# A change to a kernel

A Trainium2 kernel in Tile for eight cores. Each change is traced through the code before it is run; then its result is given, and at the end why.

## The inputs

From the reference program:

~~~python
D_MODEL = 1024
BATCH = 1
SEQ = 256
DEPTH = 2
GRID_W = 64
CTX_LEN = 256
N_HEADS = 16
QK_NOPE = 64
QK_ROPE = 32
ROPE_FREQS = QK_ROPE // 4
V_HEAD = 64
Q_LORA = 256
KV_LORA = 128
ROPE_THETA = 10000.0
ATTN_DIM = N_HEADS * V_HEAD
SM_SCALE = (QK_NOPE + QK_ROPE) ** -0.5
Q_BLOCK = 128
F_GROUPS = 4
F_GROUP_DIM = 128
FOURIER_DIM = F_GROUPS * F_GROUP_DIM
OFF_KV = Q_LORA
OFF_KR = OFF_KV + KV_LORA
OFF_F = OFF_KR + QK_ROPE
OFF_G = OFF_F + FOURIER_DIM
IN_COLS = OFF_G + 2 * D_MODEL
D_FF = 2816
N_EXPERTS = 8
TOP_K = 2
D_FF_EXPERT = 3584
N_DENSE = (DEPTH + 1) // 2
N_MOE = DEPTH // 2
ALPHA = (2 * DEPTH) ** 0.25
BETA = (8 * DEPTH) ** -0.25
LN_EPS = 1e-6
RMS_EPS = 1e-6
kernel_name = "hybrid_mla_fnet_moe_diffusion_block"
_drawn_inputs = setup_float32
def setup_float32(seed: int = 0) -> dict:
    key = jax.random.key(0)
    ks = jax.random.split(key, 32)
    def nrm(k, shape, scale):
        return jax.random.normal(k, shape, jnp.float32) * scale
    D = D_MODEL
    return {
        "x": nrm(ks[0], (BATCH, SEQ, D), 1.0),
        "c": nrm(ks[1], (BATCH, D), 1.0),
        "ctx": nrm(ks[2], (BATCH, CTX_LEN, D), 1.0),
        "c_ctx": nrm(ks[3], (D,), 1.0),
        "w_mod": nrm(ks[4], (DEPTH, D, 6 * D), 0.5 * D ** -0.5),
        "b_mod": nrm(ks[5], (DEPTH, 6 * D), 0.02),
        "w_in": nrm(ks[6], (DEPTH, D, IN_COLS), D ** -0.5),
        "g_q": 1.0 + nrm(ks[7], (DEPTH, Q_LORA), 0.02),
        "w_uq": nrm(ks[8], (DEPTH, Q_LORA, N_HEADS * (QK_NOPE + QK_ROPE)), Q_LORA ** -0.5),
        "g_kv": 1.0 + nrm(ks[9], (DEPTH, KV_LORA), 0.02),
        "w_uk": nrm(ks[10], (DEPTH, KV_LORA, N_HEADS * QK_NOPE), KV_LORA ** -0.5),
        "w_uv": nrm(ks[11], (DEPTH, KV_LORA, N_HEADS * V_HEAD), BETA * KV_LORA ** -0.5),
        "w_ao": nrm(ks[12], (DEPTH, ATTN_DIM, D), ATTN_DIM ** -0.5),
        "w_fo": nrm(ks[13], (DEPTH, FOURIER_DIM, D), BETA * FOURIER_DIM ** -0.5),
        "w_out": nrm(ks[14], (DEPTH, D, D), BETA * D ** -0.5),
        "ln1_g": 1.0 + nrm(ks[15], (DEPTH, D), 0.02),
        "ln1_b": nrm(ks[16], (DEPTH, D), 0.02),
        "ln2_g": 1.0 + nrm(ks[17], (DEPTH, D), 0.02),
        "ln2_b": nrm(ks[18], (DEPTH, D), 0.02),
        "w_ff_gate": nrm(ks[19], (N_DENSE, D, D_FF), D ** -0.5),
        "w_ff_up": nrm(ks[20], (N_DENSE, D, D_FF), BETA * D ** -0.5),
        "w_ff_down": nrm(ks[21], (N_DENSE, D_FF, D), BETA * D_FF ** -0.5),
        "w_router": nrm(ks[22], (N_MOE, D, N_EXPERTS), D ** -0.5),
        "b_router": nrm(ks[23], (N_MOE, N_EXPERTS), 0.01),
        "w_e_gate": nrm(ks[24], (N_MOE, N_EXPERTS, D, D_FF_EXPERT), D ** -0.5),
        "w_e_up": nrm(ks[25], (N_MOE, N_EXPERTS, D, D_FF_EXPERT), BETA * D ** -0.5),
        "w_e_down": nrm(ks[26], (N_MOE, N_EXPERTS, D_FF_EXPERT, D), BETA * D_FF_EXPERT ** -0.5),
    }
def setup_float32(seed=0):
    import zlib
    import numpy as np
    out = dict(_drawn_inputs(seed))
    spreads = {}
    factors = {'ctx': 8.0,
     'c_ctx': 8.0,
     'b_mod': 8.0,
     'g_q': 8.0,
     'w_uq': 8.0,
     'g_kv': 8.0,
     'w_uk': 8.0,
     'w_uv': 6.343,
     'w_ao': 6.248,
     'b_router': 57.254}
    for name, (base, spread) in spreads.items():
        noise = np.random.default_rng([zlib.crc32(name.encode()), seed]).standard_normal(out[name].shape)
        drawn = base * np.exp(spread * noise) if base else spread * noise
        out[name] = __import__('jax').numpy.asarray(drawn.astype(out[name].dtype))
    for name, factor in factors.items():
        out[name] = (out[name] * factor).astype(out[name].dtype)
    return out
def setup_inputs():
    return {k: jnp.asarray(v).astype(jnp.bfloat16) for k, v in setup_float32(0).items()}
~~~

## The kernel

This version passes the check below. Parts that the changes do not touch are left out, as marked.

~~~python
import numpy as np
import concourse.bass as bass
from concourse import mybir
CORES = ("core_a", "core_b", "hbm")
BF = mybir.dt.bfloat16
F16 = mybir.dt.float16
F32 = mybir.dt.float32
ALU = mybir.AluOpType
ACTF = mybir.ActivationFunctionType
AX = mybir.AxisListType
D = 1024
ALPHA = 4 ** 0.25
SM = 96 ** -0.5
EPS = 1e-6
GROUPS = [list(range(8))]
def input_shard_spec():
    return {
        "x": (None, CORES, None),
        "ctx": (None, CORES, None),
        "w_mod": (None, None, CORES),
        "w_uq": (None, None, CORES),
        "w_uk": (None, None, CORES),
        "w_uv": (None, None, CORES),
        "w_ff_gate": (None, None, CORES),
        "w_ff_up": (None, None, CORES),
        "w_ff_down": (None, CORES, None),
        "w_e_gate": (None, None, None, CORES),
        "w_e_up": (None, None, None, CORES),
        "w_e_down": (None, None, CORES, None),
    }
def _rope_tables():
    n = np.arange(256)
    pos = np.stack([n // 64, n % 64], 1).astype(np.float64)
    inv = 1.0 / (10000.0 ** (np.arange(8) / 8.0))
    ang = pos[:, :, None] * inv
    cos, sin = np.cos(ang), np.sin(ang)
    tab = np.zeros((128, 8, 2, 32), np.float32)
    tab[64:96] = 1.0
    for a in range(2):
        for h in range(2):
            for f in range(8):
                row = a * 16 + h * 8 + f
                tab[64 + row, :, 0, :] = cos[:, a, f].reshape(8, 32)
                tab[96 + row, :, 0, :] = (sin if h else -sin)[:, a, f].reshape(8, 32)
    return tab.reshape(128, 512)
def _dft_tables():
    n = np.arange(256)
    ang = 2 * np.pi * np.outer(n, n) / 256
    t = np.concatenate([np.cos(ang), np.sin(ang)], 1) / 16.0
    t = t.reshape(8, 32, 512).transpose(1, 0, 2)
    seq = np.concatenate([t, t], 0).astype(np.float16)
    d = np.arange(128)
    ang = 2 * np.pi * np.outer(d, d) / 128
    cd = np.stack([np.cos(ang), -np.sin(ang)], 0) / np.sqrt(128.0)
    cd = cd.reshape(2, 2, 64, 128).transpose(2, 1, 0, 3)
    return seq.reshape(64, 8 * 512), np.ascontiguousarray(cd).reshape(64, 512).astype(np.float16)
def kernel(tc, ins, outs):
    nc = tc.nc
    V, S, G, PE, SP = nc.vector, nc.scalar, nc.gpsimd, nc.tensor, nc.sync
    out = outs[0]
    rope_d = nc.inline_tensor(_rope_tables(), name="rope_tab")
    seq_np, cd_np = _dft_tables()
    seq_d = nc.inline_tensor(seq_np, name="seq_tab")
    cd_d = nc.inline_tensor(cd_np, name="cd_tab")
    id16_d = nc.inline_tensor(np.eye(128, dtype=np.float16), name="id16_tab")
    with tc.sbuf_pool(name="cst", bufs=1) as cp, tc.sbuf_pool(name="ring", bufs=10) as rp, \
            tc.sbuf_pool(name="wk", bufs=1) as wp, tc.psum_pool(name="ps", bufs=8) as pp, \
            tc.tile_pool(name="dr", bufs=1, space=bass.MemoryType.DRAM) as dp:
        def ps(name="ps"):
            return pp.tile([128, 512], F32, tag="b", name=name)
        shared = {"hr1": "hr", "part": "hr", "acc": "prt", "part1": "hr", "prt1": "cmr", "LR": "prt", "X2": "X0", "X3": "X1", "xo": "X0",
                  "h16b": "h16", "acte": "pT0", "ats1": "ats0", "atr1": "atr0", "dg": "LAT"}
        for n_ in ("sq", "xn", "h32", "ulo", "krf", "z", "m1", "th", "p32", "rt0", "rt1", "ot"):
            shared[n_] = "f2k"
        nbufs = {"f2k": 8, "pT0": 2}
        def wt(shape, dt, name, bufs=1):
            tag = shared.get(name, name)
            return wp.tile(shape, dt, name=name, tag=tag, bufs=nbufs.get(tag, bufs))
        cr = cp.tile([16, 128], BF, name="cr")
        SP.dma_start(out=cr[0:8, :], in_=ins["c"][0].rearrange("(k p) -> k p", p=128))
        SP.dma_start(out=cr[8:16, :], in_=ins["c_ctx"].rearrange("(k p) -> k p", p=128))
        xin = cp.tile([64, D], BF, name="xin")
        SP.dma_start(out=xin[0:32, :], in_=ins["x"][0])
        SP.dma_start(out=xin[32:64, :], in_=ins["ctx"][0])
        id16 = cp.tile([128, 128], F16, name="id16")
        S.dma_start(out=id16[:], in_=id16_d[:, :])
        idb = cp.tile([128, 128], BF, name="idb")
        V.tensor_copy(out=idb[:], in_=id16[:])
        vr = []
        for l in range(2):
            t = cp.tile([96, 128], BF, name=f"vr{l}")
            S.dma_start(out=t[0:48, :], in_=ins["b_mod"][l].rearrange("(k p) -> k p", p=128))
            for j, nm in enumerate(["ln1_g", "ln1_b", "ln2_g", "ln2_b"]):
                S.dma_start(out=t[48 + 8 * j:56 + 8 * j, :], in_=ins[nm][l].rearrange("(k p) -> k p", p=128))
            S.dma_start(out=t[80:82, :], in_=ins["g_q"][l].rearrange("(k p) -> k p", p=128))
            S.dma_start(out=t[82:83, :], in_=ins["g_kv"][l].rearrange("(k p) -> k p", p=128))
            vr.append(t)
        pend = []
        def wdma(out, in_):
            d = SP.dma_start(out=out, in_=in_)
            if len(pend) >= 3:
                tc.add_manual_dep(d.ins, pend[-3].ins.name,
                                  mybir.DependencyInfo(mybir.DependencyClass.Sync, mybir.DependencyReason.DATA), reason="depth")
            pend.append(d)
        def ring(name):
            return rp.tile([128, 4096], BF, tag="ring", name=name)
        class Halves:
            def __init__(self, name, src, ncol, k=8):
                self.t = []
                s_ = src.rearrange("(k p) c -> p k c", p=128)
                for i in range(0, k, 4):
                    t = ring(f"{name}{i}")[:, 0:4 * ncol].rearrange("p (k c) -> p k c", k=4)
                    for j in range(0, 4, 2):
                        wdma(out=t[:, j:j + 2, :], in_=s_[:, i + j:i + j + 2, :])
                    self.t.append(t)
            def __getitem__(self, key):
                _, k, c = key
                return self.t[k // 4][:, k % 4, c]
        def load_mod(l):
            return Halves(f"wm{l}", ins["w_mod"][l], 768)
        def load_layer(l):
            w = {}
            win = ins["w_in"][l]
            w["a"] = Halves(f"wa{l}", win[:, 0:928], 928)
            uqr = wp.tile([128, 2, 192], BF, tag="uqr", name=f"uqr{l}")
            wdma(out=uqr[:], in_=ins["w_uq"][l].rearrange("(k p) c -> p k c", p=128))
            ukr = wp.tile([128, 2, 128], BF, tag="ukr", name=f"ukr{l}")
            wdma(out=ukr[:, 0, :], in_=ins["w_uk"][l])
            wdma(out=ukr[:, 1, :], in_=ins["w_uv"][l])
            w["uqr"], w["ukr"] = uqr, ukr
            w["ga"] = Halves(f"ga{l}", win[:, 928:1952], 1024)
            w["gf"] = Halves(f"gf{l}", win[:, 1952:2976], 1024)
            w["fo"] = Halves(f"fo{l}", ins["w_fo"][l], 1024, k=4)
            w["ao"] = Halves(f"ao{l}", ins["w_ao"][l], 1024)
            w["out"] = Halves(f"ou{l}", ins["w_out"][l], 1024)
            return w
        class Pair:
            def __init__(self, name, srcs, n):
                self.t = []
                for i in range(2):
                    t = ring(f"{name}{i}")[:, 0:8 * n].rearrange("p (k g c) -> p k g c", k=4, g=2)
                    for g, s_ in enumerate(srcs):
                        wdma(out=t[:, :, g, :], in_=s_.rearrange("(k p) c -> p k c", p=128)[:, 4 * i:4 * i + 4, :])
                    self.t.append(t)
            def __getitem__(self, key):
                _, k, g, c = key
                return self.t[k // 4][:, k % 4, g, c]
        wm = [load_mod(0), None]
        W0 = load_layer(0)
        wm[1] = load_mod(1)
        ffw = Pair("ffw", [ins["w_ff_gate"][0], ins["w_ff_up"][0]], 352)
        ffd = ring("ffd")[:, 0:3 * 1024].rearrange("p (k c) -> p k c", k=3)
        wdma(out=ffd[:, 0:2, :], in_=ins["w_ff_down"][0][0:256].rearrange("(k p) c -> p k c", p=128))
        wdma(out=ffd[0:96, 2, :], in_=ins["w_ff_down"][0][256:352])
        tab = cp.tile([128, 2048], F32, name="tab")
        rope = tab[:, 0:512]
        S.dma_start(out=rope[64:128, :], in_=rope_d[64:128, :])
        seqt = tab[0:64, :].bitcast(F16).rearrange("p (r n) -> p r n", r=8)
        S.dma_start(out=seqt, in_=seq_d[:, :].rearrange("p (r n) -> p r n", r=8))
        cdt = cp.tile([64, 2, 2, 128], F16, name="cdt")
        S.dma_start(out=cdt[:], in_=cd_d[:, :].rearrange("p (j c n) -> p j c n", j=2, c=2))
        ones = cp.tile([128, 3, 1], F32, name="ones")
        mhalf = cp.tile([128, 2], F32, name="mhalf")
        V.memset(mhalf[:], -0.5)
        onef = cp.tile([64, 128], F32, name="onef")
        V.memset(onef[:], 1.0)
        idf = cp.tile([64, 64], F32, name="idf")
        V.tensor_copy(out=idf[:], in_=id16[0:64, 0:64])
        V.memset(ones[:, 0, :], 1.0 / 1024)
        V.memset(ones[:, 1, :], 1.0 / 256)
        V.memset(ones[:, 2, :], 1.0 / 128)
        vpad = []
        for hl in range(2):
            row = []
            for h in range(2):
                t = cp.tile([128, 4, 128], F16, name=f"vp{hl}{h}")
                G.memset(t[:], 0.0)
                row.append(t)
            vpad.append(row)
        krw = cp.tile([128, 8, 128], BF, name="krw")
        G.memset(krw[:], 0.0)
        ukp = cp.tile([128, 2, 128], BF, name="ukp")
        G.memset(ukp[:], 0.0)
        uq = cp.tile([128, 2, 2, 128], BF, name="uq")
        vt = []
        for l in range(2):
            p_ = pp.tile([128, 1024], BF, tag="b", name="vtp")
            PE.transpose(p_[:, 0:83], vr[l][0:83, :], idb[0:83, 0:83])
            t = cp.tile([128, 83], F32, name=f"vt{l}")
            V.tensor_copy(out=t[:], in_=p_[:, 0:83])
            vt.append(t)
        p_ = pp.tile([128, 1024], BF, tag="b", name="ctp")
        PE.transpose(p_[:, 0:16], cr[:, :], idb[0:16, 0:16])
        ct = cp.tile([128, 2, 8], F32, name="ct")
        V.tensor_copy(out=ct[:], in_=p_[:, 0:16].rearrange("p (x k) -> p x k", x=2))
        cth = cp.tile([128, 2, 8], F32, name="cth")
        S.activation(out=cth[:], in_=ct[:], func=ACTF.Tanh, scale=0.5)
        V.scalar_tensor_tensor(out=ct[:], in0=cth[:], scalar=1.0, in1=ct[:], op0=ALU.add, op1=ALU.mult)
        V.tensor_scalar(out=ct[:], in0=ct[:], scalar1=0.5, scalar2=None, op0=ALU.mult)
        sc = cp.tile([128, 2, 2, 8], F16, name="sc")
        V.tensor_copy(out=sc[:, 0], in_=ct[:])
        V.tensor_tensor(out=sc[:, 1], in0=ct[:], in1=sc[:, 0], op=ALU.subtract)
        scv = sc[:].rearrange("p h x k -> p (h x) k")
        mod = [None, None]
        def do_mod(l):
            p_ = ps("modp")
            for m in range(6):
                for k in range(8):
                    PE.matmul(p_[:, 4 * m:4 * m + 4], lhsT=wm[l][:, k, 128 * m:128 * m + 128], rhs=scv[:, :, k],
                              start=k == 0, stop=k == 7)
            pv = p_[:, 0:24].rearrange("p (m h x) -> p m h x", m=6, h=2)
            own = wt([128, 6, 2], F32, f"modo{l}")
            tmp = wt([128, 6, 2], F32, f"modt{l}")
            V.tensor_copy(out=tmp[:], in_=pv[:, :, 1, :])
            V.tensor_tensor(out=own[:], in0=pv[:, :, 0, :], in1=tmp[:], op=ALU.add)
            allm = wt([128, 8, 12], F32, f"moda{l}")
            exchange(allm[:], own[:].rearrange("p m x -> p (m x)"), repeat="R p f -> S p R f")
            md = cp.tile([128, 6, 8, 2], F32, name=f"mod{l}")
            V.tensor_tensor(out=md[:].rearrange("p c k x -> p (c k) x"),
                            in0=allm[:].rearrange("p r (m x) -> p (r m) x", x=2),
                            in1=vt[l][:, 0:48].unsqueeze(2).broadcast_to([128, 48, 2]), op=ALU.add)
            for ci in (1, 4):
                V.tensor_scalar(out=md[:, ci], in0=md[:, ci], scalar1=1.0, scalar2=None, op0=ALU.add)
            for ci in (2, 5):
                V.tensor_scalar(out=md[:, ci], in0=md[:, ci], scalar1=0.5, scalar2=None, op0=ALU.mult)
            mod[l] = md
        def exchange(dst, src, repeat=None, rearrange=None):
            with tc.collective(replica_groups=GROUPS, shared_outs=[dst], sems=1) as cc:
                (recv,) = cc.sems
                kw = {"repeat": repeat} if repeat else {"rearrange": rearrange}
                inc = cc.remote_dma_broadcast_einops(dst, src, remote_sem=recv, **kw)
                cc.wait_inc(recv, inc, acquire=[dst])
        def modbc(l, ci, nx):
            return mod[l][:, ci, :, 0:nx].unsqueeze(3).broadcast_to([128, 8, nx, 32])
        def v4(ap, nx):
            return ap.rearrange("p k (x i) -> p k x i", x=nx)
        def vbc(l, off, T):
            return vt[l][:, off:off + 8].unsqueeze(2).broadcast_to([128, 8, T])
        def bcast_rows(cols, T):
            n = len(cols)
            dg = wt([64, 2, 64], F32, "dgl", bufs=2)
            for i, c in enumerate(cols):
                V.tensor_scalar(out=dg[0:T, i, 0:T], in0=idf[0:T, 0:T], scalar1=c, scalar2=None, op0=ALU.mult)
            p_ = ps("bc")
            o = p_[:, 0:n * T].rearrange("p (n t) -> p n t", n=n)
            PE.matmul(o, lhsT=onef[0:T, :], rhs=dg[0:T, 0:n, 0:T], start=True, stop=True)
            return o
        def ln(z, T, nm):
            sq = wt([128, 8, 64], F32, "sq")[:, :, 0:T]
            S.activation(out=sq, in_=z, func=ACTF.Square)
            p_ = ps("lnp")
            for k in range(8):
                PE.matmul(p_[0:T, 0:1], lhsT=z[:, k, :], rhs=ones[:, 0, 0:1], start=k == 0, stop=k == 7)
            for k in range(8):
                PE.matmul(p_[0:T, 1:2], lhsT=sq[:, k, :], rhs=ones[:, 0, 0:1], start=k == 0, stop=k == 7)
            st = wt([64, 4], F32, "lnst", bufs=2)
            V.tensor_copy(out=st[0:T, 0:1], in_=p_[0:T, 0:1])
            V.tensor_tensor(out=st[0:T, 1:2], in0=st[0:T, 0:1], in1=st[0:T, 0:1], op=ALU.mult)
            V.scalar_tensor_tensor(out=st[0:T, 1:2], in0=p_[0:T, 1:2], scalar=EPS, in1=st[0:T, 1:2], op0=ALU.add, op1=ALU.subtract)
            G.tensor_tensor(out=st[0:T, 2:3], in0=st[0:T, 1:2], in1=mhalf[0:T, 0:1], op=ALU.pow)
            V.tensor_tensor(out=st[0:T, 3:4], in0=st[0:T, 0:1], in1=st[0:T, 2:3], op=ALU.mult)
            bc = bcast_rows([st[0:T, 2:3], st[0:T, 3:4]], T)
            xn = wt([128, 8, 64], F32, "xn", bufs=2)[:, :, 0:T]
            V.tensor_tensor(out=xn, in0=z, in1=bc[:, 0, :].unsqueeze(1).broadcast_to([128, 8, T]), op=ALU.mult)
            V.tensor_tensor(out=xn, in0=xn, in1=bc[:, 1, :].unsqueeze(1).broadcast_to([128, 8, T]), op=ALU.subtract)
            return xn
        def modulate(xn, l, csc, csh, nx):
            T = 32 * nx
            h = wt([128, 8, 64], F32, "h32", bufs=2)[:, :, 0:T]
            V.tensor_tensor(out=v4(h, nx), in0=v4(xn, nx), in1=modbc(l, csc, nx), op=ALU.mult)
            V.tensor_tensor(out=v4(h, nx), in0=v4(h, nx), in1=modbc(l, csh, nx), op=ALU.add)
            return h
        def affine(xn, l, og, T, nm):
            x_ = wt([128, 8, 64], F32, nm)[:, :, 0:T]
            V.tensor_tensor(out=x_, in0=xn, in1=vbc(l, og, T), op=ALU.mult)
            V.tensor_tensor(out=x_, in0=x_, in1=vbc(l, og + 8, T), op=ALU.add)
            return x_
        p_ = pp.tile([128, 1024], BF, tag="b", name="xtp")
        for k in range(8):
            PE.transpose(p_[:, 64 * k:64 * k + 64], xin[:, 128 * k:128 * k + 128], idb[0:64, 0:64])
        X = wt([128, 8, 64], F32, "X0")
        V.tensor_copy(out=X[:], in_=p_[:, 0:512].rearrange("p (k t) -> p k t", k=8))
        X = X[:]
        xn0 = ln(X, 64, "l0")
        do_mod(0)
        def layer_mixer(l, X, xn, W):
            last = l == 1
            nx = 1 if last else 2
            T = 32 * nx
            NT = 256 * nx
# ... lines 291 to 331 left out
            LAT = wt([128, 2, 4, 64], F16, "LAT")
            S.copy(out=LAT[:, 0], in_=L32[:])
            V.tensor_tensor(out=LAT[:, 1], in0=L32[:], in1=LAT[:, 0], op=ALU.subtract)
            LR = wt([128, 8, 2, 4, 64], F16, "LR")
# ... lines 336 to 342 left out
            U = wt([64, 512], F16, "U")
            V.tensor_tensor(out=U[:], in0=pu[0:64, :], in1=ulo[:], op=ALU.add)
            UR = wt([64, 8, 64], F16, "UR")
# ... lines 346 to 363 left out
            def rci(ap, n2):
                return ap.rearrange("p (r c i) -> p c r i", r=8, c=n2)
            def cri(ap, n2):
                return ap.rearrange("p (c r i) -> p c r i", r=8, c=n2)
# ... lines 368 to 412 left out
            def scores(c_, h, qb):
                k0 = 0 if c_ == 0 else 2
                n = 512 - 128 * k0
                s_ = ps("s")
                PE.matmul(s_[:, 0:n], lhsT=qT[h][:, 256 * c_ + 128 * qb:256 * c_ + 128 * qb + 128],
                          rhs=kT[h][:, 128 * k0:512], start=True, stop=True)
                st_[c_, h, qb] = s_
# ... lines 420 to 433 left out
            def transp(c_, h, qb):
                p16, dgr = st_[c_, h, qb]
                nk = 4 if c_ == 0 else 2
                if qb == 0:
                    pT[c_, h] = wt([128, 4, 256], F16, f"pT{h}", bufs=2)
                pt = ps("ptp")
                for j in range(nk):
                    PE.matmul(pt[:, 128 * j:128 * j + 128], lhsT=p16[:, 128 * j:128 * j + 128], rhs=dgr[:], start=True, stop=True)
                (V.tensor_copy if qb else S.copy)(out=pT[c_, h][:, 0:nk, 128 * qb:128 * qb + 128],
                                                  in_=pt[:, 0:128 * nk].rearrange("p (j q) -> p j q", j=nk))
            def values(c_):
                k0 = 0 if c_ == 0 else 2
                nk = 4 - k0
                po = ps("o")
                seq = [(h, j, hl) for h in range(2) for j in range(nk) for hl in range(2)]
                for i, (h, j, hl) in enumerate(seq):
                    PE.matmul(po[:, 0:256], lhsT=vpad[hl][h][:, k0 + j, :], rhs=pT[c_, h][:, j, :], start=i == 0, stop=i == len(seq) - 1)
                pov = po[:, 0:256].rearrange("p (s i) -> p s i", s=8)
                S.copy(out=ats[:, :, 0, c_, :], in_=pov)
                if not last:
                    V.tensor_tensor(out=ats[:, :, 1, c_, :], in0=pov, in1=ats[:, :, 0, c_, :], op=ALU.subtract)
# ... lines 455 to 493 left out
            def v8(p):
                return p[:, 0:8 * T].rearrange("p (m t) -> p m t", m=8)
# ... lines 496 to 508 left out
            if not last:
                V.tensor_tensor(out=mT[:, :, 1, 0:T], in0=m1, in1=mT[:, :, 0, 0:T], op=ALU.subtract)
            py = ps("y")
            for m in range(8):
                for k in range(8):
                    for hl in range(nhl):
                        PE.matmul(py[:, T * m:T * m + T], lhsT=W["out"][:, k, 128 * m:128 * m + 128], rhs=mT[:, k, hl, 0:T],
                                  start=k == 0 and hl == 0, stop=k == 7 and hl == nhl - 1)
            return resid(l, 2, X[:, :, 0:T], v8(py), nx)
        def resid(l, cg, X, pyv, nx):
            T = 32 * nx
            z = wt([128, 8, 64], F32, "z")[:, :, 0:T]
            V.tensor_tensor(out=v4(z, nx), in0=v4(pyv, nx), in1=modbc(l, cg, nx), op=ALU.mult)
            V.scalar_tensor_tensor(out=z, in0=X, scalar=ALPHA, in1=z, op0=ALU.mult, op1=ALU.add)
            return z
        z = layer_mixer(0, X, xn0, W0)
        X1 = affine(ln(z, 64, "a"), 0, 48, 64, "X1")
        h2 = modulate(ln(X1, 64, "b"), 0, 4, 3, 2)
        h16 = wt([128, 8, 64], F16, "h16")
        V.tensor_copy(out=h16[:], in_=h2)
        do_mod(1)
        W1 = load_layer(1)
        hr = wt([128, 8, 8, 64], F16, "hr")
        exchange(hr[:].rearrange("p r k t -> p r (k t)"), h16[:].rearrange("p k t -> p (k t)"), repeat="R p f -> S p R f")
        act = wt([128, 3, 512], F16, "act")
        for m in range(3):
            M = 128 if m < 2 else 96
            pg, pu = ps("fg"), ps("fu")
            for g, p_ in ((0, pg), (1, pu)):
                for k in range(8):
                    PE.matmul(p_[0:M, :], lhsT=ffw[:, k, g, 128 * m:128 * m + M], rhs=hr[:, :, k, :], start=k == 0, stop=k == 7)
            th = wt([128, 512], F32, "th", bufs=2)
            S.activation(out=th[0:M, :], in_=pg[0:M, :], func=ACTF.Tanh, scale=0.5)
            V.scalar_tensor_tensor(out=th[0:M, :], in0=th[0:M, :], scalar=1.0, in1=pg[0:M, :], op0=ALU.add, op1=ALU.mult)
            V.tensor_tensor(out=act[0:M, m, :], in0=th[0:M, :], in1=pu[0:M, :], op=ALU.mult)
        part = wt([128, 8, 8, 64], F16, "part")
        for m in range(8):
            pd = ps("fd")
            for kk in range(3):
                K = 128 if kk < 2 else 96
                PE.matmul(pd[:], lhsT=ffd[0:K, kk, 128 * m:128 * m + 128], rhs=act[0:K, kk, :], start=kk == 0, stop=kk == 2)
            (S.copy if m % 2 else V.tensor_copy)(out=part[:, :, m, :], in_=pd[:].rearrange("p (s t) -> p s t", s=8))
        prt = wt([128, 8, 8, 64], F16, "prt")
        exchange(prt[:].rearrange("p r m t -> p r (m t)"), part[:].rearrange("p s m t -> p s (m t)"), rearrange="R p S f -> S p R f")
        pf = ps("fsum")
        for r in range(8):
            PE.matmul(pf[:], lhsT=id16[:], rhs=prt[:, r].rearrange("p m t -> p (m t)"), start=r == 0, stop=r == 7)
        z = resid(0, 5, X1, pf[:].rearrange("p (m t) -> p m t", m=8), 2)
        X2 = affine(ln(z, 64, "c"), 0, 64, 64, "X2")
        ew = []
        z = layer_mixer(1, X2, ln(X2, 64, "d"), W1)
        X3 = affine(ln(z, 32, "e"), 1, 48, 32, "X3")
        h2 = modulate(ln(X3, 32, "f"), 1, 4, 3, 1)
        hm = wt([128, 8, 2, 32], F16, "hm")
        S.copy(out=hm[:, :, 0, :], in_=h2)
        V.tensor_tensor(out=hm[:, :, 1, :], in0=h2, in1=hm[:, :, 0, :], op=ALU.subtract)
        h16 = wt([128, 8, 32], F16, "h16b")
        V.tensor_copy(out=h16[:], in_=h2)
        hr1 = wt([128, 8, 8, 32], F16, "hr1")
        exchange(hr1[:].rearrange("p r k t -> p r (k t)"), h16[:].rearrange("p k t -> p (k t)"), repeat="R p f -> S p R f")
        wr = wt([128, 8, 8], BF, "wr")
        S.dma_start(out=wr[:], in_=ins["w_router"][0].rearrange("(k p) e -> p k e", p=128))
        br = wt([32, 8], BF, "br")
        S.dma_start(out=br[:], in_=ins["b_router"][0:1, :].partition_broadcast(32) if False else ins["b_router"][0:1, :].broadcast_to([32, 8]))
        pr = ps("rt")
        for k in range(8):
            for hl in range(2):
                PE.matmul(pr[0:32, 0:8], lhsT=hm[:, k, hl, :], rhs=wr[:, k, :], start=k == 0 and hl == 0, stop=k == 7 and hl == 1)
        lg = wt([32, 8], F32, "lg")
        V.tensor_tensor(out=lg[:], in0=pr[0:32, 0:8], in1=br[:], op=ALU.add)
        top = wt([32, 8], F32, "top")
        V.max(out=top[:], in_=lg[:])
        nmx = wt([32, 1], F32, "nmx")
        V.tensor_scalar(out=nmx[:], in0=top[:, 0:1], scalar1=-1.0, scalar2=None, op0=ALU.mult)
        el = wt([32, 8], F32, "el")
        S.activation(out=el[:], in_=lg[:], func=ACTF.Exp, bias=nmx[:])
        V.scalar_tensor_tensor(out=el[:], in0=lg[:], scalar=top[:, 1:2], in1=el[:], op0=ALU.is_ge, op1=ALU.mult)
        es = wt([32, 1], F32, "es")
        V.tensor_reduce(out=es[:], in_=el[:], axis=AX.X, op=ALU.add)
        V.reciprocal(out=es[:], in_=es[:])
        V.tensor_scalar(out=el[:], in0=el[:], scalar1=es[:], scalar2=None, op0=ALU.mult)
        dg = wt([32, 8, 32], F32, "dg")
        V.tensor_tensor(out=dg[:], in0=el[:].unsqueeze(2).broadcast_to([32, 8, 32]),
                        in1=id16[0:32, 0:32].unsqueeze(1).broadcast_to([32, 8, 32]), op=ALU.mult)
        o32 = cp.tile([32, 128], F32, name="o32")
        G.memset(o32[:], 1.0)
        pc = ps("cmb")
        PE.matmul(pc[:, 0:256], lhsT=o32[:], rhs=dg[:].rearrange("p e t -> p (e t)"), start=True, stop=True)
        cmo = wt([128, 256], F16, "cmo")
        V.tensor_copy(out=cmo[:], in_=pc[:, 0:256])
        cmr = wt([128, 8, 8, 32], F16, "cmr")
        exchange(cmr[:].rearrange("p r e t -> p r (e t)"), cmo[:], repeat="R p f -> S p R f")
        acc = wt([128, 8, 256], F32, "acc")
        for e in range(8):
            gu = Pair(f"gu{e}", [ins["w_e_gate"][0, e], ins["w_e_up"][0, e]], 448)
            dw = ring(f"dw{e}").rearrange("p (k c) -> p k c", k=4)
            for hh in range(2):
                wdma(out=dw[0:112, 2 * hh:2 * hh + 2], in_=ins["w_e_down"][0, e].rearrange("(k p) c -> p k c", p=112)[:, 2 * hh:2 * hh + 2])
            acte = wt([128, 4, 256], F16, "acte", bufs=2)
            for m in range(4):
                pgu = ps("eg")
                for g in range(2):
                    for k in range(8):
                        PE.matmul(pgu[0:112, 256 * g:256 * g + 256], lhsT=gu[:, k, g, 112 * m:112 * m + 112],
                                  rhs=hr1[:, :, k, :], start=k == 0, stop=k == 7)
                th = wt([128, 512], F32, "th", bufs=2)
                t1 = th[0:112, 0:256]
                S.activation(out=t1, in_=pgu[0:112, 0:256], func=ACTF.Tanh, scale=0.5)
                V.scalar_tensor_tensor(out=t1, in0=t1, scalar=1.0, in1=pgu[0:112, 0:256], op0=ALU.add, op1=ALU.mult)
                V.tensor_tensor(out=t1, in0=t1, in1=pgu[0:112, 256:512], op=ALU.mult)
                V.tensor_tensor(out=acte[0:112, m, :].rearrange("p (r t) -> p r t", r=8),
                                in0=t1.rearrange("p (r t) -> p r t", r=8), in1=cmr[0:112, :, e, :], op=ALU.mult)
            for m2_ in range(4):
                pd = ps("ed")
                for j in range(2):
                    m = 2 * m2_ + j
                    for kk in range(4):
                        PE.matmul(pd[:, 256 * j:256 * j + 256], lhsT=dw[0:112, kk, 128 * m:128 * m + 128],
                                  rhs=acte[0:112, kk, :], start=kk == 0, stop=kk == 3)
                av = acc[:, 2 * m2_:2 * m2_ + 2, :]
                pdv = pd[:].rearrange("p (j t) -> p j t", j=2)
                if e == 0:
                    S.copy(out=av, in_=pdv)
                else:
                    V.tensor_tensor(out=av, in0=av, in1=pdv, op=ALU.add)
        part = wt([128, 8, 8, 32], F16, "part1")
        V.tensor_copy(out=part[:].rearrange("p s m t -> p m s t"), in_=acc[:].rearrange("p m (s t) -> p m s t", s=8))
        prt = wt([128, 8, 8, 32], F16, "prt1")
        exchange(prt[:].rearrange("p r m t -> p r (m t)"), part[:].rearrange("p s m t -> p s (m t)"), rearrange="R p S f -> S p R f")
        pf = ps("fsum")
        for r in range(8):
            PE.matmul(pf[:, 0:256], lhsT=id16[:], rhs=prt[:, r].rearrange("p m t -> p (m t)"), start=r == 0, stop=r == 7)
        z = resid(1, 5, X3, pf[:, 0:256].rearrange("p (m t) -> p m t", m=8), 1)
        xo = affine(ln(z, 32, "g"), 1, 64, 32, "xo")
        xb = wt([128, 8, 32], BF, "xb")
        V.tensor_copy(out=xb[:], in_=xo)
        pt = pp.tile([128, 1024], BF, tag="b", name="otp")
        for k in range(8):
            PE.transpose(pt[0:32, 128 * k:128 * k + 128], xb[:, k, :], idb[:])
        ot = wt([32, 1024], BF, "ot")
        V.tensor_copy(out=ot[:], in_=pt[0:32, :])
        oall = dp.tile([8, 32, 1024], BF, name="oall")
        exchange(oall[:], ot[:], repeat="R p f -> S R p f")
        SP.dma_start(out=out[0].rearrange("(r p) f -> r p f", p=32), in_=oall[:])
~~~

## The check

Each version is built for the chip and then run in the instruction-level simulator with its race detector on. The run must end, and the outputs must be finite and agree with the reference within bounds. A version can fail by a data race, a semaphore race, a deadlock, NaN or inf, wrong values, a read of memory that it has not written, or a refusal by the build. The simulator fills memory that was never written with NaN and refuses most reads of bytes that still belong to an earlier tile. Tile gives a tile its slot at its first write; tiles of one tag take their slots in the order in which the code first writes them, while other ready work may be reordered; a deadlock over slots is found when the kernel is built. The race detector takes semaphore waits and drains, with what follows from them, as order. Queue order serves between TensorE's matmuls and transposes, except in the row-tile case below; on another engine it does not order a compute instruction's write after an earlier compute instruction's read, whatever the distance. It also counts as data races, when nothing orders them, two engines on one PSUM bank and 32-partition quadrant, reads included; two matmuls from different row tiles of one tiling mode into one bank and quadrant; and two Pool instructions in which different Q7 cores both read or both write the same 16 partitions, the cores being counted from each operand's start partition. A wait on an engine's compute instruction covers its earlier compute instructions. Most reads of SBUF or PSUM bytes last written under another tensor's name are refused, padding included.

## Change 1, to the kernel above

~~~diff
--- before.py
+++ after.py
@@ -1,3 +1,4 @@
+import ml_dtypes
 import numpy as np
 import concourse.bass as bass
 from concourse import mybir
@@ -24,9 +25,9 @@
         "w_ff_gate": (None, None, CORES),
         "w_ff_up": (None, None, CORES),
         "w_ff_down": (None, CORES, None),
-        "w_e_gate": (None, None, None, CORES),
-        "w_e_up": (None, None, None, CORES),
-        "w_e_down": (None, None, CORES, None),
+        "w_e_gate": (None, CORES, None, None),
+        "w_e_up": (None, CORES, None, None),
+        "w_e_down": (None, CORES, None, None),
     }
 def _rope_tables():
     n = np.arange(256)
@@ -62,14 +63,17 @@
     seq_np, cd_np = _dft_tables()
     seq_d = nc.inline_tensor(seq_np, name="seq_tab")
     cd_d = nc.inline_tensor(cd_np, name="cd_tab")
+    eye_d = nc.inline_tensor(np.eye(8, dtype=np.float32), name="eye_tab")
+    tri_d = nc.inline_tensor(np.triu(np.ones((128, 128)), 1).astype(ml_dtypes.bfloat16), name="tri_tab")
+    iota_d = nc.inline_tensor(np.arange(256).reshape(1, 256).astype(ml_dtypes.bfloat16), name="iota_tab")
     id16_d = nc.inline_tensor(np.eye(128, dtype=np.float16), name="id16_tab")
     with tc.sbuf_pool(name="cst", bufs=1) as cp, tc.sbuf_pool(name="ring", bufs=10) as rp, \
             tc.sbuf_pool(name="wk", bufs=1) as wp, tc.psum_pool(name="ps", bufs=8) as pp, \
             tc.tile_pool(name="dr", bufs=1, space=bass.MemoryType.DRAM) as dp:
         def ps(name="ps"):
             return pp.tile([128, 512], F32, tag="b", name=name)
-        shared = {"hr1": "hr", "part": "hr", "acc": "prt", "part1": "hr", "prt1": "cmr", "LR": "prt", "X2": "X0", "X3": "X1", "xo": "X0",
-                  "h16b": "h16", "acte": "pT0", "ats1": "ats0", "atr1": "atr0", "dg": "LAT"}
+        shared = {"hall": "hr", "yT": "hr", "Hs": "prt", "yS": "prt", "htok": "mT", "Pm": "U", "Pc": "UR", "Cm": "LAT", "part": "hr", "part1": "hr", "prt1": "cmr", "LR": "prt", "X2": "X0", "X3": "X1", "xo": "X0",
+                  "h16b": "h16", "acte": "pT0", "ats1": "ats0", "atr1": "atr0"}
         for n_ in ("sq", "xn", "h32", "ulo", "krf", "z", "m1", "th", "p32", "rt0", "rt1", "ot"):
             shared[n_] = "f2k"
         nbufs = {"f2k": 8, "pT0": 2}
@@ -159,6 +163,15 @@
         S.dma_start(out=seqt, in_=seq_d[:, :].rearrange("p (r n) -> p r n", r=8))
         cdt = cp.tile([64, 2, 2, 128], F16, name="cdt")
         S.dma_start(out=cdt[:], in_=cd_d[:, :].rearrange("p (j c n) -> p j c n", j=2, c=2))
+        pid = SP.partition_id()
+        sel = cp.tile([128, 8], F32, name="sel")
+        SP.dma_start(out=sel[:], in_=eye_d[bass.ds(pid, 1), :].broadcast_to([128, 8]))
+        tri = cp.tile([128, 128], BF, name="tri")
+        S.dma_start(out=tri[:], in_=tri_d[:, :])
+        iota = cp.tile([128, 256], BF, name="iota")
+        S.dma_start(out=iota[:], in_=iota_d[0:1, :].broadcast_to([128, 256]))
+        oneb = cp.tile([128, 128], BF, name="oneb")
+        V.memset(oneb[:], 1.0)
         ones = cp.tile([128, 3, 1], F32, name="ones")
         mhalf = cp.tile([128, 2], F32, name="mhalf")
         V.memset(mhalf[:], -0.5)
@@ -230,6 +243,14 @@
                 kw = {"repeat": repeat} if repeat else {"rearrange": rearrange}
                 inc = cc.remote_dma_broadcast_einops(dst, src, remote_sem=recv, **kw)
                 cc.wait_inc(recv, inc, acquire=[dst])
+        def token_gather(dst, src):
+            with tc.collective(replica_groups=GROUPS, shared_outs=[dst[:]], sems=1) as cc:
+                (recv,) = cc.sems
+                inc = 0
+                for b in range(2):
+                    inc += cc.remote_dma_broadcast_einops(dst[:, b, :], src[16 * b:16 * b + 16, :], remote_sem=recv,
+                                                          repeat="R i f -> S (R i) f")
+                cc.wait_inc(recv, inc, acquire=[dst[:]])
         def modbc(l, ci, nx):
             return mod[l][:, ci, :, 0:nx].unsqueeze(3).broadcast_to([128, 8, nx, 32])
         def v4(ap, nx):
@@ -555,17 +576,37 @@
             PE.matmul(pf[:], lhsT=id16[:], rhs=prt[:, r].rearrange("p m t -> p (m t)"), start=r == 0, stop=r == 7)
         z = resid(0, 5, X1, pf[:].rearrange("p (m t) -> p m t", m=8), 2)
         X2 = affine(ln(z, 64, "c"), 0, 64, 64, "X2")
-        ew = []
+        ew = {}
+        def load_expert(g):
+            c0 = 512 * g
+            r_ = []
+            for nm in ("w_e_gate", "w_e_up"):
+                t = ring(f"{nm}{g}").rearrange("p (k c) -> p k c", k=8)
+                s_ = ins[nm][0, 0].rearrange("(k p) c -> p k c", p=128)
+                for h in range(2):
+                    wdma(out=t[:, 4 * h:4 * h + 4, :], in_=s_[:, 4 * h:4 * h + 4, c0:c0 + 512])
+                r_.append(t)
+            t = ring(f"w_e_down{g}").rearrange("p (k c) -> p k c", k=4)
+            s_ = ins["w_e_down"][0, 0, c0:c0 + 512].rearrange("(k p) c -> p k c", p=128)
+            for h in range(2):
+                wdma(out=t[:, 2 * h:2 * h + 2, :], in_=s_[:, 2 * h:2 * h + 2, :])
+            r_.append(t)
+            return r_
         z = layer_mixer(1, X2, ln(X2, 64, "d"), W1)
         X3 = affine(ln(z, 32, "e"), 1, 48, 32, "X3")
         h2 = modulate(ln(X3, 32, "f"), 1, 4, 3, 1)
         hm = wt([128, 8, 2, 32], F16, "hm")
         S.copy(out=hm[:, :, 0, :], in_=h2)
         V.tensor_tensor(out=hm[:, :, 1, :], in0=h2, in1=hm[:, :, 0, :], op=ALU.subtract)
-        h16 = wt([128, 8, 32], F16, "h16b")
-        V.tensor_copy(out=h16[:], in_=h2)
-        hr1 = wt([128, 8, 8, 32], F16, "hr1")
-        exchange(hr1[:].rearrange("p r k t -> p r (k t)"), h16[:].rearrange("p k t -> p (k t)"), repeat="R p f -> S p R f")
+        hb = wt([128, 8, 32], BF, "hb")
+        V.tensor_copy(out=hb[:], in_=h2)
+        pt = pp.tile([128, 1024], BF, tag="b", name="htp")
+        for k in range(8):
+            PE.transpose(pt[0:32, 128 * k:128 * k + 128], hb[:, k, :], idb[:])
+        htok = wt([32, 1024], BF, "htok")
+        V.tensor_copy(out=htok[:], in_=pt[0:32, :])
+        hall = wt([128, 2, 1024], BF, "hall")
+        token_gather(hall, htok)
         wr = wt([128, 8, 8], BF, "wr")
         S.dma_start(out=wr[:], in_=ins["w_router"][0].rearrange("(k p) e -> p k e", p=128))
         br = wt([32, 8], BF, "br")
@@ -587,52 +628,108 @@
         V.tensor_reduce(out=es[:], in_=el[:], axis=AX.X, op=ALU.add)
         V.reciprocal(out=es[:], in_=es[:])
         V.tensor_scalar(out=el[:], in0=el[:], scalar1=es[:], scalar2=None, op0=ALU.mult)
-        dg = wt([32, 8, 32], F32, "dg")
-        V.tensor_tensor(out=dg[:], in0=el[:].unsqueeze(2).broadcast_to([32, 8, 32]),
-                        in1=id16[0:32, 0:32].unsqueeze(1).broadcast_to([32, 8, 32]), op=ALU.mult)
-        o32 = cp.tile([32, 128], F32, name="o32")
-        G.memset(o32[:], 1.0)
-        pc = ps("cmb")
-        PE.matmul(pc[:, 0:256], lhsT=o32[:], rhs=dg[:].rearrange("p e t -> p (e t)"), start=True, stop=True)
-        cmo = wt([128, 256], F16, "cmo")
-        V.tensor_copy(out=cmo[:], in_=pc[:, 0:256])
-        cmr = wt([128, 8, 8, 32], F16, "cmr")
-        exchange(cmr[:].rearrange("p r e t -> p r (e t)"), cmo[:], repeat="R p f -> S p R f")
-        acc = wt([128, 8, 256], F32, "acc")
-        for e in range(8):
-            gu = Pair(f"gu{e}", [ins["w_e_gate"][0, e], ins["w_e_up"][0, e]], 448)
-            dw = ring(f"dw{e}").rearrange("p (k c) -> p k c", k=4)
-            for hh in range(2):
-                wdma(out=dw[0:112, 2 * hh:2 * hh + 2], in_=ins["w_e_down"][0, e].rearrange("(k p) c -> p k c", p=112)[:, 2 * hh:2 * hh + 2])
-            acte = wt([128, 4, 256], F16, "acte", bufs=2)
-            for m in range(4):
-                pgu = ps("eg")
-                for g in range(2):
-                    for k in range(8):
-                        PE.matmul(pgu[0:112, 256 * g:256 * g + 256], lhsT=gu[:, k, g, 112 * m:112 * m + 112],
-                                  rhs=hr1[:, :, k, :], start=k == 0, stop=k == 7)
-                th = wt([128, 512], F32, "th", bufs=2)
-                t1 = th[0:112, 0:256]
-                S.activation(out=t1, in_=pgu[0:112, 0:256], func=ACTF.Tanh, scale=0.5)
-                V.scalar_tensor_tensor(out=t1, in0=t1, scalar=1.0, in1=pgu[0:112, 0:256], op0=ALU.add, op1=ALU.mult)
-                V.tensor_tensor(out=t1, in0=t1, in1=pgu[0:112, 256:512], op=ALU.mult)
-                V.tensor_tensor(out=acte[0:112, m, :].rearrange("p (r t) -> p r t", r=8),
-                                in0=t1.rearrange("p (r t) -> p r t", r=8), in1=cmr[0:112, :, e, :], op=ALU.mult)
-            for m2_ in range(4):
-                pd = ps("ed")
-                for j in range(2):
-                    m = 2 * m2_ + j
-                    for kk in range(4):
-                        PE.matmul(pd[:, 256 * j:256 * j + 256], lhsT=dw[0:112, kk, 128 * m:128 * m + 128],
-                                  rhs=acte[0:112, kk, :], start=kk == 0, stop=kk == 3)
-                av = acc[:, 2 * m2_:2 * m2_ + 2, :]
-                pdv = pd[:].rearrange("p (j t) -> p j t", j=2)
-                if e == 0:
-                    S.copy(out=av, in_=pdv)
-                else:
-                    V.tensor_tensor(out=av, in0=av, in1=pdv, op=ALU.add)
+        call = wt([128, 2, 8], F32, "call")
+        token_gather(call, el)
+        cs = wt([128, 2, 8], F32, "cs")
+        V.tensor_tensor(out=cs[:], in0=call[:], in1=sel[:].unsqueeze(1).broadcast_to([128, 2, 8]), op=ALU.mult)
+        ce = wt([128, 2], F32, "ce")
+        V.tensor_reduce(out=ce[:], in_=cs[:], axis=AX.X, op=ALU.add)
+        mk = wt([128, 2], F32, "mk")
+        V.tensor_scalar(out=mk[:], in0=ce[:], scalar1=0.0, scalar2=None, op0=ALU.is_gt)
+        mkb = wt([128, 2], BF, "mkb")
+        V.tensor_copy(out=mkb[:], in_=mk[:])
+        pp_ = ps("pos")
+        PE.matmul(pp_[:, 0:2], lhsT=tri[:], rhs=mkb[:], start=True, stop=True)
+        PE.matmul(pp_[:, 2:4], lhsT=oneb[:], rhs=mkb[:], start=True, stop=True)
+        pos = wt([128, 4], F32, "pos")
+        V.tensor_copy(out=pos[:], in_=pp_[:, 0:4])
+        V.tensor_tensor(out=pos[:, 1:2], in0=pos[:, 1:2], in1=pos[:, 2:3], op=ALU.add)
+        nf = wt([1, 1], F32, "nf")
+        V.tensor_tensor(out=nf[:], in0=pos[0:1, 2:3], in1=pos[0:1, 3:4], op=ALU.add)
+        ni = wt([1, 1], mybir.dt.int32, "ni")
+        V.tensor_scalar(out=ni[:], in0=nf[:], scalar1=64.0, scalar2=None, op0=ALU.max)
+        nreg = PE.value_load(ni[0:1, 0:1], min_val=64, max_val=256)
+        shp = PE.shape_register(0)
+        ms = PE.move_shape([shp], [[(1, nreg)]])
+        Pm = wt([128, 2, 256], BF, "Pm")
+        for b in range(2):
+            V.tensor_scalar(out=Pm[:, b, :], in0=iota[:], scalar1=pos[:, b:b + 1], scalar2=mk[:, b:b + 1],
+                            op0=ALU.is_equal, op1=ALU.mult)
+        Hs = wt([128, 8, 256], BF, "Hs")
+        for kk in range(4):
+            ph = ps("hs")
+            for j in range(2):
+                k = 2 * kk + j
+                for b in range(2):
+                    PE.matmul(ph[:, 256 * j:256 * j + 256], lhsT=hall[:, b, 128 * k:128 * k + 128], rhs=Pm[:, b, :],
+                              start=b == 0, stop=b == 1)
+            (V.tensor_copy if kk % 2 else S.copy)(out=Hs[:, 2 * kk:2 * kk + 2, :], in_=ph[:].rearrange("p (j t) -> p j t", j=2))
+        yacc = [ps(f"y{i}") for i in range(4)]
+        for i in range(4):
+            V.memset(yacc[i][:], 0.0)
+        Pc = wt([128, 2, 256], F16, "Pc")
+        for b in range(2):
+            V.tensor_scalar(out=Pc[:, b, :], in0=iota[:], scalar1=pos[:, b:b + 1], scalar2=ce[:, b:b + 1],
+                            op0=ALU.is_equal, op1=ALU.mult)
+        pct = pp.tile([128, 1024], F16, tag="b", name="pct")
+        for q in range(2):
+            for b in range(2):
+                PE.transpose(pct[:, 256 * q + 128 * b:256 * q + 128 * b + 128], Pc[:, b, 128 * q:128 * q + 128], id16[:])
+        Cm = wt([128, 2, 256], F16, "Cm")
+        for q in range(2):
+            V.tensor_scalar(out=Cm[:, q, :].rearrange("p (r b i) -> p b r i", r=8, b=2),
+                            in0=pct[:, 256 * q:256 * q + 256].rearrange("p (b r i) -> p b r i", b=2, r=8),
+                            scalar1=0.5, scalar2=None, op0=ALU.mult)
+        acts = {}
+        def dyn(*a, **k):
+            i_ = PE.matmul(*a, **k)
+            return i_
+        def hidden(t):
+            g, j = divmod(t, 4)
+            if g not in ew:
+                ew[g] = load_expert(g)
+            gw, uw, _ = ew[g]
+            p_ = ps("eg")
+            for h, w_ in enumerate((gw, uw)):
+                for k in range(8):
+                    dyn(p_[:, 256 * h:256 * h + 256].shape_from_register(shp), lhsT=w_[:, k, 128 * j:128 * j + 128],
+                        rhs=Hs[:, k, :].shape_from_register(shp), start=k == 0, stop=k == 7)
+            t1 = wt([128, 512], F32, "th", bufs=2)[:, 0:256]
+            S.activation(out=t1, in_=p_[:, 0:256], func=ACTF.Tanh, scale=0.5)
+            V.scalar_tensor_tensor(out=t1, in0=t1, scalar=1.0, in1=p_[:, 0:256], op0=ALU.add, op1=ALU.mult)
+            a_ = wt([128, 256], BF, "ea", bufs=4)
+            V.tensor_tensor(out=a_[:], in0=t1, in1=p_[:, 256:512], op=ALU.mult)
+            acts[t] = a_
+        def down(t):
+            g, j = divmod(t, 4)
+            for m in range(8):
+                dyn(yacc[m // 2][:, 256 * (m % 2):256 * (m % 2) + 256].shape_from_register(shp),
+                    lhsT=ew[g][2][:, j, 128 * m:128 * m + 128], rhs=acts[t][:].shape_from_register(shp),
+                    start=t == 0, stop=t == 27)
+        for t in range(30):
+            if t < 28:
+                hidden(t)
+            if t >= 2:
+                down(t - 2)
+        yT = wt([128, 8, 256], F16, "yT")
+        for i in range(4):
+            (V.tensor_copy if i % 2 else S.copy)(out=yT[:, 2 * i:2 * i + 2, :], in_=yacc[i][:].rearrange("p (j t) -> p j t", j=2))
+        yS = wt([128, 2, 1024], F16, "yS")
+        for q in range(2):
+            py = pp.tile([128, 1024], F16, tag="b", name="yst")
+            for m in range(8):
+                PE.transpose(py[:, 128 * m:128 * m + 128], yT[:, m, 128 * q:128 * q + 128], id16[:])
+            (V.tensor_copy if q else S.copy)(out=yS[:, q, :], in_=py[:])
         part = wt([128, 8, 8, 32], F16, "part1")
-        V.tensor_copy(out=part[:].rearrange("p s m t -> p m s t"), in_=acc[:].rearrange("p m (s t) -> p m s t", s=8))
+        for i in range(4):
+            p_ = ps("sct")
+            for j in range(2):
+                m = 2 * i + j
+                for q in range(2):
+                    PE.matmul(p_[:, 256 * j:256 * j + 256], lhsT=yS[:, q, 128 * m:128 * m + 128], rhs=Cm[:, q, :],
+                              start=q == 0, stop=q == 1)
+            (V.tensor_copy if i % 2 else S.copy)(out=part[:, :, 2 * i:2 * i + 2, :].rearrange("p s m t -> p m s t"),
+                                                 in_=p_[:].rearrange("p (m s t) -> p m s t", m=2, s=8))
         prt = wt([128, 8, 8, 32], F16, "prt1")
         exchange(prt[:].rearrange("p r m t -> p r (m t)"), part[:].rearrange("p s m t -> p s (m t)"), rearrange="R p S f -> S p R f")
         pf = ps("fsum")
~~~

### Trace

1. Hunks in the diff's order.
- Import of `ml_dtypes`. Expert weights are sharded by expert instead of by hidden column.
- Three inline tables: `eye_d`, `tri_d`, `iota_d`.
- `shared` drops `hr1`, `acc`, `acte`'s former user and `dg`. It maps `hall`, `yT` to `hr`, `Hs`, `yS` to `prt`, `htok` to `mT`, `Pm` to `U`, `Pc` to `UR`, `Cm` to `LAT`.
- Constants `sel`, `tri`, `iota`, `oneb`.
- `token_gather`: two broadcasts on one semaphore.
- `load_expert`: three 8 KiB ring tiles per 512 hidden columns.
- Tokens are gathered as rows in `hall`.
- Routing counts go to a TensorE register and a shape register. Permutations are built, and the expert runs with register-sized matmuls into `eg` and `yacc`. The result is scattered into `part1`.

2. Sharding. Each core now has `w_e_gate[0, 0]` of shape 1024 x 3584 and `w_e_down[0, 0]` of 3584 x 1024. `load_expert(g)` slices 512g to 512g+512. Trips g=0, 3, 6 give 0:512, 1536:2048, 3072:3584. Seven groups of four 128-column tiles make t=0..27, all in bounds. A gate tile holds 8 x 512 = 4096 elements, a whole ring tile, and so does the down tile.

3. Does the ring of 10 block? `hidden(t)` loads a new group at t=4, 8, ..., while `down(t-2)` still needs the previous group for two trips. That is 6 live tiles, under 10. `ea` has 4 slots: at t, `acts[t]`, `acts[t-1]` and `acts[t-2]` are live, three in all. No slot cycle appears here.

4. Tag sizes. `hall` and `yT` take 4 KiB per partition in an 8 KiB `hr` slot. `Hs` and `yS` take 4 KiB in the 8 KiB `prt`. `Pm` takes 2 x 256 x 2 = 1024 bytes, as does `U` (512 x 2). `Cm` takes 1024, equal to `LAT` (2 x 4 x 64 x 2). `yT` is first written after the last `hs` matmul has read `hall`. `part1` follows the transposes of `yT`, and `yS` follows the last read of `Hs` at t=27. Each predecessor in a slot finishes reading without its successor, so no circular wait arises.

5. Token order. `dst[:, b, :]` at partition 16r+i receives core r's row 16b+i, which is token 32r+16b+i. `Cm` views its output as `(r b i)` and the transposed input as `(b r i)`, which restores that order. Both broadcasts add to `inc` before the single `wait_inc`, so the wait needs both full counts.

6. Positions. `triu(..., 1)` as `lhsT` gives a sum over k<m, an exclusive prefix. `pos[:, 1:2]` adds the block-0 count from the `oneb` matmul. Integers up to 255 are exact in the bf16 `iota`. Both `pos` matmuls are single matmuls in disjoint columns, so clearing bits does no harm. The `hs` groups finish j=0 before j=1 starts, so those sums hold.

7. Operand legality. The fp16 transposes write fp16 PSUM with unit steps and even runs, which the Trainium skill's PSUM page says land at their own addresses. VectorE may read fp16 from PSUM. `V.memset` on `yacc` is fp32, a legal write. No Pool instruction gains a PSUM operand. On the register calls (`partition_id`, `move_shape`, `shape_from_register`) the Trainium skill does not say, so no refusal is inferred from them.

8. PSUM slots. Four `yacc` banks stay live from the memsets until the `yT` copies. `pct`, `eg` and later tiles rotate through the other four, each of which is read and released. Eight slots suffice.

9. Runtime width. `ni` is max(count, 64), and `nreg` lies between 64 and 256. Each of 256 tokens picks two of eight experts, so the counts sum to 512 and average 64. A core whose expert receives 64 or fewer tokens gets n=64, and such a core must exist. On it, the shape `[[(1, nreg)]]` makes each matmul cover 64 columns, not 256.

10. Who writes all of `eg`? For t=0, h=0 the matmuls write columns 0:64 of `p_[:, 0:256]`, and h=1 writes 256:320. No memset touches `p_`; the memsets cover `yacc` only. Then `S.activation(out=t1, in_=p_[:, 0:256], func=ACTF.Tanh, scale=0.5)` reads columns 0:256. Columns 64:256 have no writer under this tile's name.

11. Could those columns be harmless? Their results reach only `a_[:, 64:256]`, and `down` reads `acts[t][:].shape_from_register(shp)`, the first 64 columns. So they do not enter the answer. Yet the read itself is made. The `eg` slot is a recycled bank: earlier `ps` tiles filled the whole 512 columns, for instance `hs`. The check refuses most reads of bytes last written under another tensor's name. The following `scalar_tensor_tensor` reads the same columns, and `in1=p_[:, 256:512]` reads 320:512 likewise. At t=14 and t=27 a new `eg` tile has the same hole.

12. `yacc` accumulation. For t=0, m=0 the start matmul writes columns 0:n of bank 0. Then m=1 starts in columns 256:256+n of the same bank. The PSUM page says that a first matmul clears the bits of the whole 2 KiB bank over its quadrants. So m=0's bits are clear. At t=1, m=0 without start overwrites instead of adding, and t=0's share is lost. m=1 keeps its bits. The same happens for m=2, 4, 6. Does the memset close it? VectorE writes do not alter the bits, so no. Half the output channels lose 128 of 3584 hidden units, with finite values.

13. Reading `yacc` whole at the end does close: `V.memset(yacc[i][:], 0.0)` writes all 512 columns under that name before the partial matmuls.

14. Weighing. Two faults stand. The `eg` read at `hidden(0)` precedes any `down`, since `down(0)` runs only in trip t=2 and needs `acts[0]`. It occurs on every schedule, on any core with n<256. By the PSUM page the lost partial sums would appear only in the final comparison. The forecast is a refused read of stale PSUM columns. If the register-sized write were credited with its full static width, wrong values would be the fallback.

Verdict before the run: it reads memory that it has not written, or goes out of bounds (chance of passing: 4 in 100).

### Result

The version read memory that it had not written, or went out of bounds.

~~~text
concourse.bass_interp.WorkerFailure: Worker process crashed during simulation: 1 (exit code 1), 2 (exit code 1), 3 (exit code 1), 4 (exit code 1), 5 (exit code 1), 6 (exit code 1), 7 (exit code 1), 8 (exit code 1)
Worker 1 raised RuntimeError: Attempt to read data for psum tensor eg_2562 (id: 108) accessed memory that's potentially conflicting with
- hs_2516 (line 74, id: 100)
(The other workers' errors are in this exception's `raised`, and on stderr.)
~~~

## Trying a fix

Steps 10 and 11 found it: `eg_2562` is read whole while register-sized matmuls leave columns with `hs_2516` bytes. A repair must write every read column under the `eg` name. Step 12's lost `yacc` sums need mending too: the memset zeros suit accumulation without any start.

~~~diff
--- before.py
+++ after.py
@@ -691,4 +691,5 @@
             gw, uw, _ = ew[g]
             p_ = ps("eg")
+            V.memset(p_[:], 0.0)
             for h, w_ in enumerate((gw, uw)):
                 for k in range(8):
@@ -706,5 +707,5 @@
                 dyn(yacc[m // 2][:, 256 * (m % 2):256 * (m % 2) + 256].shape_from_register(shp),
                     lhsT=ew[g][2][:, j, 128 * m:128 * m + 128], rhs=acts[t][:].shape_from_register(shp),
-                    start=t == 0, stop=t == 27)
+                    start=False, stop=t == 27)
         for t in range(30):
             if t < 28:
~~~

The memset gives every `eg` column a writer before the matmuls, so the full-width reads meet zeros beyond the register width. Without a start, each `yacc` matmul adds to zero or overwrites zero at first, then adds, whichever bits the bank held. No tile or slot is added. What remains open is the order of the shape-register move before its matmuls, the values through bf16, and any fault further on in the scatter. Chance of passing: 75 in 100.

The patched version stopped with an error in the simulator.

~~~text
concourse.bass_interp.WorkerFailure: Worker process crashed during simulation: 1 (exit code 1), 2 (exit code 1), 3 (exit code 1), 4 (exit code 1), 5 (exit code 1), 6 (exit code 1), 7 (exit code 1), 8 (exit code 1)
Worker 1 raised RuntimeError: I-2631: start=False matmul into y0_2534 outside an open accumulation group in that PSUM bank (none started, already stopped, or the data belongs to another group): missing start=True?
(The other workers' errors are in this exception's `raised`, and on stderr.)
~~~

### A second try, on top of the first

The first try's cause holds and the `eg` read is gone: the message now comes from `down`. Its patch fell short for `yacc`. With `start=False` throughout, I-2631 adds into `y0_2534`, where only `V.memset` has written, and a VectorE write opens no accumulation group. Restoring `start=t == 0` would bring back step 12: m=1 clears the bits of m=0 in their shared bank. A stop at t=27 for the even m would likewise come before the odd m's last matmul. One group around both halves serves each bank. A full-width matmul of zeros with `start=True` opens it and writes all 512 columns, replacing the memset; the register-sized matmuls add without start or stop; a last full-width matmul of zeros stops it. This suits every n and both halves alike.

~~~diff
--- before.py
+++ after.py
@@ -665,7 +665,9 @@
                               start=b == 0, stop=b == 1)
             (V.tensor_copy if kk % 2 else S.copy)(out=Hs[:, 2 * kk:2 * kk + 2, :], in_=ph[:].rearrange("p (j t) -> p j t", j=2))
+        zb = wt([128, 512], BF, "h16b")
+        V.memset(zb[:], 0.0)
         yacc = [ps(f"y{i}") for i in range(4)]
         for i in range(4):
-            V.memset(yacc[i][:], 0.0)
+            PE.matmul(yacc[i][:], lhsT=zb[:, 0:128], rhs=zb[:], start=True, stop=False)
         Pc = wt([128, 2, 256], F16, "Pc")
         for b in range(2):
@@ -707,5 +709,5 @@
                 dyn(yacc[m // 2][:, 256 * (m % 2):256 * (m % 2) + 256].shape_from_register(shp),
                     lhsT=ew[g][2][:, j, 128 * m:128 * m + 128], rhs=acts[t][:].shape_from_register(shp),
-                    start=False, stop=t == 27)
+                    start=False, stop=False)
         for t in range(30):
             if t < 28:
@@ -713,4 +715,6 @@
             if t >= 2:
                 down(t - 2)
+        for i in range(4):
+            PE.matmul(yacc[i][:], lhsT=zb[:, 0:128], rhs=zb[:], start=False, stop=True)
         yT = wt([128, 8, 256], F16, "yT")
         for i in range(4):
~~~

Each `yacc` bank now has one group, opened over all its columns before `down(0)` and stopped after `down(27)`, so no partial sum loses its bits and the final reads find 512 written columns. `zb` takes 1024 bytes in the `h16` slot, idle since layer 0, so no space is added. Risks are the order of the shape-register move, bf16 error in the expert, and a fault hidden in the scatter. Chance of passing: 80 in 100.

The patched version passed the check.

The run confirms that the `eg` memset and the `yacc` patch together satisfy the check (nothing was run on a chip). By the rule on starts, the `yacc` patch cures the lost sums. The `eg` memset cures the refused read, but the used columns compute as before, so on a chip it would only quiet the check; it adds 28 VectorE writes, each before its tile's matmuls. Eight matmuls of zeros and one memset of `zb` replace four memsets. Nothing of the change is given up. Dropping the old starts over zeros from `V.memset` was refused by the simulator, although by the PSUM page that form gives the right sums on trn2. Neither the `eg` memset nor the `yacc` patch was tested alone.

## Why change 1 failed

The rule comes from the check: most reads of bytes last written under another tensor's name are refused, whether or not the result is used. Before the change, the `eg` matmuls wrote both 256-column halves at full width on the partitions read.

The second rule: a first matmul clears the bits of its whole bank over the quadrants it writes, so two sums open at once in one bank and quadrant cannot each have a start. One start before both serves, as does, on trn2, a region zeroed first and no start at all. The Trainium skill's PSUM page states this. The simulator asks besides that the accumulating matmuls here fall within an open group, which a VectorE memset does not provide. Before the change, each `ed` sum closed before the next began, and the total was kept in `acc` in SBUF.

By the code, a chip is not harmed by the `eg` read: the operations are per column, and `down` takes only the first `nreg`. It would be harmed by the two open sums.

The trace in hindsight. The forecast was right, by the right cause. Steps 9 to 11 decided it, and the message settles step 14's doubt about width. One slip, in step 1: "`shared` drops `hr1`, `acc`, `acte`'s former user and `dg`". The dictionary loses just `hr1`, `acc` and `dg`; `"acte": "pT0"` stays, and it has no bearing on the result.

Step 12's second fault agrees with the PSUM rule on starts: four of eight `m` would lose t=0, 128 of 3584 hidden units. It was never run by itself, so step 14's "would appear only in the final comparison" stays untested; the first try's run shows that the simulator also follows open groups and can stop on them. The patched version does not have the fault: one start per bank, over all its columns, comes before every register-sized matmul into `yacc`.

To carry over. When a matmul's width becomes a runtime value, compare it with every fixed-width read of that PSUM tile, and ask who wrote the remaining columns under that tile's name. Also check that a second start in the same bank does not clear the bits of a sum still open, and, for the simulator, that sums open at once in one bank run inside a group that a matmul has opened. Sums that finish one after another may each have their own start.
